# A change to a kernel

A Trainium2 kernel in raw Bass. Each change is traced through the code before it is run; then its result is given, and at the end why.

## The inputs

From the reference program:

~~~python
D_MODEL = 1024
BATCH = 1
SEQ = 512
DEPTH = 2
GRID_W = 64
CTX_LEN = 256
HEAD_DIM = 64
NA_HEADS = 4
NA_WIN_R = 8
NA_WIN_C = 16
NA_QCB = 16
NA_BAND = 32
FNET_GROUPS = 4
FNET_GROUP_DIM = 64
SWA_HEADS = 4
SWA_KV_HEADS = 2
SWA_WINDOW = 128
SWA_BLOCK = 128
HGRN_HEADS = 4
HGRN_DK = 64
HGRN_DV = 64
HGRN_CHUNK = 64
ROPE_THETA = 10000.0
EPS = 1e-6
W_A = NA_HEADS * HEAD_DIM
W_B = FNET_GROUPS * FNET_GROUP_DIM
W_C = SWA_HEADS * HEAD_DIM
W_C_KV = SWA_KV_HEADS * HEAD_DIM
W_DK = HGRN_HEADS * HGRN_DK
W_DV = HGRN_HEADS * HGRN_DV
D_MIX = W_A + W_B + W_C + W_DV
IN_SPLITS = (W_A, W_A, W_A, W_B, W_C, W_C_KV, W_C_KV, W_DK, W_DK, W_DK, W_DV, W_DV)
D_IN = sum(IN_SPLITS)
D_FF = -(-8 * D_MODEL // (3 * 256)) * 256
kernel_name = "hybrid_natten_fnet_swa_hgrn2_dit"
F32 = jnp.float32
_drawn_inputs = setup_inputs
def setup_inputs(seed: int = 0) -> dict:
    key = jax.random.key(seed)
    ks = jax.random.split(key, 20)
    nrm = lambda k, shape, s: jax.random.normal(k, shape, F32) * s
    return {
        'x': nrm(ks[0], (BATCH, SEQ, D_MODEL), 1.0),
        'c': nrm(ks[1], (BATCH, D_MODEL), 1.0),
        'ctx': nrm(ks[2], (BATCH, CTX_LEN, D_MODEL), 1.0),
        'c_ctx': nrm(ks[3], (D_MODEL,), 1.0),
        'w_ada': nrm(ks[4], (DEPTH, D_MODEL, 6 * D_MODEL), 0.5 * D_MODEL ** -0.5),
        'b_ada': nrm(ks[5], (DEPTH, 6 * D_MODEL), 0.02),
        'g_pre_mix': 1.0 + nrm(ks[6], (DEPTH, D_MODEL), 0.1),
        'g_post_mix': 1.0 + nrm(ks[7], (DEPTH, D_MODEL), 0.1),
        'g_pre_ffn': 1.0 + nrm(ks[8], (DEPTH, D_MODEL), 0.1),
        'g_post_ffn': 1.0 + nrm(ks[9], (DEPTH, D_MODEL), 0.1),
        'w_in': nrm(ks[10], (DEPTH, D_MODEL, D_IN), D_MODEL ** -0.5),
        'w_out': nrm(ks[11], (DEPTH, D_MIX, D_MODEL), D_MIX ** -0.5),
        'na_rpb': nrm(ks[12], (DEPTH, NA_HEADS, 2 * NA_WIN_R - 1, 2 * NA_WIN_C - 1), 0.2),
        'w_fnet': nrm(ks[13], (DEPTH, W_B, W_B), W_B ** -0.5),
        'swa_sink': nrm(ks[14], (DEPTH, SWA_HEADS), 1.0),
        'hgrn_lb_logits': nrm(ks[15], (2, DEPTH, W_DK), 1.0),
        'hgrn_norm_g': 1.0 + nrm(ks[16], (DEPTH, W_DV), 0.1),
        'w_ffn_in': nrm(ks[17], (DEPTH, D_MODEL, 2 * D_FF), D_MODEL ** -0.5),
        'w_ffn_out': nrm(ks[18], (DEPTH, D_FF, D_MODEL), D_FF ** -0.5),
    }
def setup_inputs(seed=0):
    import zlib
    import numpy as np
    out = dict(_drawn_inputs(seed))
    spreads = {}
    factors = {'na_rpb': 8.0, 'swa_sink': 8.0, 'hgrn_lb_logits': 3.341}
    for name, (base, spread) in spreads.items():
        noise = np.random.default_rng([zlib.crc32(name.encode()), seed]).standard_normal(out[name].shape)
        drawn = base * np.exp(spread * noise) if base else spread * noise
        out[name] = __import__('jax').numpy.asarray(drawn.astype(out[name].dtype))
    for name, factor in factors.items():
        out[name] = (out[name] * factor).astype(out[name].dtype)
    return out
~~~

## The kernel

This version passes the check below. Parts that the changes do not touch are left out, as marked.

~~~python
from contextlib import ExitStack
import numpy as np
import concourse.bass as bass
from concourse import mybir
from concourse.alu_op_type import AluOpType as ALU
ACT = mybir.ActivationFunctionType
AX_X = mybir.AxisListType.X
F32 = mybir.dt.float32
F32R = mybir.dt.float32r
U8 = mybir.dt.uint8
P = 128
D = 1024
NC = D // P
LAT, CTX = 512, 256
TOK = LAT + CTX
DEPTH = 2
DFF = 2816
GRID_W, ROWS = 64, LAT // 64
HD = 64
EPS = 1e-6
NEG = -1e30
SCALE = HD ** -0.5
KA, VA, KS, VS, FF, FB, IV, QA, UB, QS, QD, GD = 0, 2, 4, 5, 6, 8, 10, 12, 14, 16, 18, 20
N_PROJ, N_PROJ_CTX = 22, 12
FFN_CHUNKS = (8, 8, 6)
N_OUT = NC
SH1, SC1, GT1, SH2, SC2, GT2 = (NC * i for i in range(6))
N_ADA = 6 * NC
ADA_FIRST = (SC1 + NC) // 2
G_PRE_MIX, G_POST_MIX, G_PRE_FFN, G_POST_FFN = range(4)
RPB_W = 64
RPB_PAD = 16
BAND = 32
BAND0 = (0, 8, 24, 32)
LEVELS = 7
KEYS = 640
STREAMS = ((0, LAT, 0), (LAT, TOK, 1))
def tile_counts(layer):
    g = layer * 49
    at = {"proj": g}
    g += N_PROJ // 2
    at["wout"] = g
    g += N_OUT // 2
    for p, kc in enumerate(FFN_CHUNKS):
        at["in", p] = g
        g += kc
        at["out", p] = g
        g += N_OUT // 2
    at["end"] = g
    return at
N_PAIRS = tile_counts(DEPTH - 1)["end"]
def backwards(ap):
    dims = [list(d) for d in ap.ap]
    step, n = dims[-1]
    return bass.AP(ap.tensor, ap.offset + step * (n - 1), dims[:-1] + [[-step, n]])
def attention_plan(kind, layer):
    return [(True, t) for t in range(4)] + ([(False, t) for t in range(2)] if layer < DEPTH - 1 else [])
def hybrid_kernel(nc, xT, cvec, wstream, adaT, badaT, gT, rpb, wf, sink, lbT, hgT, dftL, dftC, dftD, rotm,
                  rope, swamask, namask, lvmask, sqc, out):
    with ExitStack() as ctx:
        def sem(name):
            return ctx.enter_context(nc.semaphore(name))
        top = [(nc.sbuf_base + 63) // 64 * 64]
        ctx.enter_context(nc.sbuf_tensor("arena", [P, 212_600], U8))
        def region(nbytes):
            top[0] += nbytes
            return top[0] - nbytes
        def at(name, shape, dt, base, off=0):
            return nc.alloc_sbuf_tensor_at(name, shape, dt, offset=base + off)
        CH = TOK * 4
        r_x, r_h, r_big, r_f = region(NC * CH), region(2 * NC * CH), region(N_PROJ * CH), region(NC * CH)
        r_w, r_ada, r_cb = region(3 * 2 * D * 4), region(2 * D * 4), region(2 * D * 4)
# ... lines 73 to 81 left out
        tmp = at("tmp", [P, 2, TOK], F32, r_big, 18 * CH)
        lnms = at("lnms", [P, TOK], F32, r_big, 20 * CH)
        rstd = at("rstd", [P, TOK], F32, r_big, 21 * CH)
        f_t = at("f_t", [P, NC, TOK], F32, r_f)
        raw = at("raw", [P, 2, D], F32, r_w)
        w_hi = at("w_hi", [P, 2, NC, P], F32R, r_w, 2 * D * 4)
        w_lo = at("w_lo", [P, 2, NC, P], F32R, r_w, 4 * D * 4)
        ada_0 = [at("ada_0a", [P, 12, D], F32, r_big), at("ada_0b", [P, 4, D], F32, r_f)]
        ada_w = at("ada_w", [P, 2, D], F32, r_ada)
        c_b = at("c_b", [P, 2, D], F32, r_cb)
        small_top = [0]
        def small(name, shape, dt=F32):
            n = int(np.prod(shape[1:])) * (4 if dt == F32 else 1)
            small_top[0] += (n + 31) // 32 * 32
            assert small_top[0] <= 5700
            return at(name, shape, dt, r_sm, small_top[0] - (n + 31) // 32 * 32)
        consts = small("consts", [P, 3, P])
        ones, ident, blockones = consts[:, 0], consts[:, 1], consts[:, 2]
        ada_c = [small(f"ada_c{l}", [P, N_ADA, 2]) for l in range(DEPTH)]
# ... lines 101 to 153 left out
        ps = [ctx.enter_context(nc.psum_tensor(f"ps{i}", [P, 1024], F32)) for i in range(4)]
        ps_out = [ps[3][:, 0:512], ps[3][:, 512:1024]]
        ps_v = ps[2][:, 512:1024]
        raw_ld = [sem(f"raw_loaded{u}") for u in range(2)]
        w_hi_done, w_lo_done = sem("w_hi_done"), sem("w_lo_done")
        blk_done = sem("block_product_done")
        bank_free = [sem(f"block_bank_free{u}") for u in range(2)]
# ... lines 161 to 192 left out
        def by_pair(name):
            return [sem(f"{name}{p}") for p in range(2)]
# ... lines 195 to 202 left out
        TP = [tile_counts(l) for l in range(DEPTH)]
        full = [l < DEPTH - 1 for l in range(DEPTH)]
        width = [TOK if f else LAT for f in full]
        MIXERS = 4
# ... lines 207 to 213 left out
        def totals(p, i, off):
            if i == 0:
                return u_t[:, FF + p, 0:1], 2 * TOK
            return ha[p][:, 0, off:off + 1], TOK
        def turned(rows, m, blocks):
            step, n = rows.ap[1]
            return bass.AP(rows.tensor, rows.offset, [list(rows.ap[0]), [step + m, 2], [2 * m, blocks], [1, m]])
        def first_units(k):
            return ada_0[0][:, 2 * k:2 * k + 2] if k < 6 else ada_0[1][:, 2 * k - 12:2 * k - 10]
        @block.sync
        def _(sp):
            for v in range(2):
                sp.dma_start(c_b[:, v], bass.AP(cvec.tensor, v * D, [[0, P], [1, D]])).then_inc(s_cin, 16)
            for k in range(ADA_FIRST):
                if k == ADA_FIRST // 2 + 1:
                    sp.wait_ge(x_ld[0], 16)
                sp.dma_start(first_units(k), adaT[2 * k:2 * k + 2].rearrange("u p d -> p u d")).then_inc(ada_0_ld[k], 16)
                if k == ADA_FIRST // 2:
                    for u in range(2):
                        sp.dma_start(raw[:, u], wstream[u]).then_inc(raw_ld[u], 16)
            def stream(g0, g1):
                with sp.Fori(g0, g1) as g:
                    for u in range(2):
                        sp.wait_ge(w_lo_done, 2 * g + (u - 1))
                        sp.dma_start(raw[:, u], wstream[2 * g + u]).then_inc(raw_ld[u], 16)
            def mixer_tables(l):
                sp.wait_ge(blk_done, 2 * TP[l]["wout"])
                sp.dma_start(na_m[:], namask).then_inc(na_mask, 16)
                for cb in range(4):
                    if cb == 2:
                        sp.wait_ge(mix_done, MIXERS * l + 1)
                        sp.dma_start(sw_r[:], rotm).then_inc(rope_ld, 16)
                        sp.dma_start(sw_cs[:], rope).then_inc(rope_ld, 16)
                    if cb >= 2:
                        sp.wait_ge(na_bias, 4 * l + cb - 1)
                    for rq in range(ROWS):
                        off = (l * 15 + 7 - rq) * 4 * RPB_W + BAND0[cb] - 16 * cb + RPB_PAD
                        src = bass.AP(rpb.tensor, off, [[1, 16], [RPB_W, 4 * ROWS], [1, BAND]])
                        dst = na_r[16 * rq:16 * rq + 16, cb % 2].rearrange("p (n c) -> p n c", c=BAND)
                        sp.dma_start(dst, src).then_inc(na_ld[cb % 2], 16)
                sp.wait_ge(mix_done, MIXERS * l + 2)
                sp.dma_start(sw_m[:], swamask).then_inc(at_ld, 16)
                sp.dma_start(hmask_f[:], lvmask).then_inc(hg_ld, 16)
            first = 1
            for l in range(DEPTH):
                stream(first, TP[l]["wout"] + 2)
                mixer_tables(l)
                first = TP[l]["wout"] + 2
            stream(first, N_PAIRS)
            outT = out.rearrange("(c p) t -> p c t", p=P)
            for c in range(0, NC, 2):
                sp.wait_ge(x_upd, 2 * DEPTH * NC - NC + c + 2)
                sp.dma_start(outT[:, c:c + 2], x[:, c:c + 2, 0:LAT]).then_inc(s_out, 16)
            sp.wait_ge(s_out, 16 * NC // 2)
        @block.gpsimd
        def _(pool):
            def ada_loads(p0, n):
                with pool.Fori(p0, p0 + n) as q:
                    for u in range(2):
                        pool.wait_ge(ada_done, 4 * q + (2 * u - 1))
                        pool.dma_start(ada_w[:, u], adaT[2 * q + (2 * ADA_FIRST + u)]).then_inc(ada_ld[u], 16)
            chain = [0]
            def link(ins):
                chain[0] += 1
                ins.then_inc(pool_chain, 1)
                pool.wait_ge(pool_chain, chain[0])
            def squares(g0, b0, n, T):
                for b in range(b0, min(b0 + n, N_OUT - 1)):
                    pool.wait_ge(bank_free[b % 2], g0 + b // 2 + 2)
                    f = f_t[:, b, 0:T]
                    link(pool.tensor_tensor(sq[:, 1 if b == 0 else 0, 0:T], f, f, ALU.mult))
                    if b:
                        link(pool.tensor_tensor(sq[:, 1, 0:T], sq[:, 1, 0:T], sq[:, 0, 0:T], ALU.add))
                    if b == N_OUT - 2:
                        pool.sem_inc(sq_sum, 1)
            def hgrn_queries(l):
                T = width[l]
# ... lines 291 to 299 left out
                for i in range(LEVELS):
                    m = 1 << i
                    nq = T // (2 * m)
                    for p in range(2):
# ... lines 304 to 309 left out
                        a = bass.AP(a.tensor, a.offset + rows + 1, [list(a.ap[0]), [-rows - 1, 2], [2, nq], [0, m]])
                        pool.tensor_tensor(q, q, a, ALU.mult).then_inc(hg_q[p], 1)
                    if i:
                        off += TOK // m
# ... lines 314 to 380 left out
        def _(act):
            chain = [0]
            def link(ins):
                chain[0] += 1
                ins.then_inc(act_chain, 1)
                act.wait_ge(act_chain, chain[0])
            def split_hi(g, u):
                act.wait_ge(raw_ld[u], 16 * g + 32)
                act.wait_ge(blk_done, 2 * g + (u + 1))
                act.activation(w_hi[:, u].rearrange("p c n -> p (c n)"), raw[:, u], ACT.Copy).then_inc(w_hi_done, 1)
            def copy_phase(g0, n, dst, b0, T):
                with act.Fori(0, n) as i:
                    for u in range(2):
                        act.wait_ge(blk_done, 2 * i + (2 * g0 + u + 1))
                        act.activation(dst[:, 2 * i + (b0 + u), 0:T], ps[u][:, 0:T], ACT.Copy)\
                           .then_inc(bank_free[u], 1)
                        split_hi(i + g0, u)
            def splits_only(g0, n, last):
                if n - last > 0:
                    with act.Fori(0, n - last) as i:
                        for u in range(2):
                            split_hi(i + g0, u)
            def ffn_in(g0, n, T):
                with act.Fori(0, n) as i:
                    act.wait_ge(blk_done, 2 * i + (2 * g0 + 1))
                    act.wait_ge(bank_free[1], i + (g0 + 1))
                    act.activation(tmp[:, 0, 0:T], ps[0][:, 0:T], ACT.Silu).then_inc(bank_free[0], 1)
                    split_hi(i + g0, 0)
                    split_hi(i + g0, 1)
                    act.wait_ge(bank_free[1], i + (g0 + 2))
                    act.activation(hid_hi[:, i, 0:T], tmp[:, 1, 0:T], ACT.Copy).then_inc(hid_hi_done, 1)
            nsq, nn = [0], [0]
            def mean_square(src, T, ready):
                for c in range(NC):
                    ready(c)
                    if nsq[0] >= 2:
                        act.wait_ge(sq_used, nsq[0] - 1)
                    act.activation(sq[:, c % 2, 0:T], src[:, c, 0:T], ACT.Square).then_inc(sq_ready, 1)
                    nsq[0] += 1
                inverse_root(T)
            def inverse_root(T):
                act.wait_ge(sq_used, nsq[0])
                link(act.activation(lnms[:, 0:T], ps[2][:, 0:T], ACT.Ln, bias=eps_c[:, 0:1], scale=1.0 / D))
                act.activation(rstd[:, 0:T], lnms[:, 0:T], ACT.Exp, scale=-0.5).then_inc(rstd_ready, 1)
            def late_mean_square(T):
                act.activation(lnms[:, 0:T], f_t[:, NC - 1, 0:T], ACT.Square).then_inc(sq_ready, 1)
                nsq[0] += 1
                inverse_root(T)
            def pre_norm(T, ready):
                mean_square(x, T, ready)
                for c in range(NC):
                    for lo, hi, v in STREAMS[:2 if T == TOK else 1]:
                        act.wait_ge(scaled, nn[0] + 1)
                        nn[0] += 1
                        act.activation(h_hi[:, c, lo:hi], tmp[:, c % 2, lo:hi], ACT.Identity,
                                       bias=col_sh[:, c, v:v + 1]).then_inc(hhi_ready, 1)
            def attention(kind, l):
                tiles = attention_plan(kind, l)
                u0 = unit0[kind, l]
                U = 4 * len(tiles)
# ... lines 441 to 444 left out
                for s in range(U + 2):
                    if s >= 2:
# ... lines 447 to 449 left out
                        if u0 + v >= 2:
                            act.wait_ge(at_pv, u0 + v - 1)
                        act.activation(pt_sb[:, v % 2, 0:n], ps[2][:, 0:n], ACT.Copy).then_inc(at_tc, 1)
                    if s < U:
                        n = (384 if kind == "swa" else 256) * tiles[s // 4][0] + 256
# ... lines 455 to 471 left out
            for l in range(DEPTH):
# ... lines 473 to 484 left out
                for j in range(T // P):
                    act.wait_ge(fn_a, sum(width[:l]) // P + j + 1)
                    act.activation(fn_ab[:, j], ps[j % 2][:, 0:512], ACT.Copy).then_inc(fn_abe, 1)
                for blk in (QD, QD + 1, GD, GD + 1):
                    act.activation(u_t[:, blk, 0:T], u_t[:, blk, 0:T], ACT.Silu)
# ... lines 490 to 498 left out
                for p in range(2):
                    for d in range(2):
                        act.wait_ge(hg_kt[p], 2 * l + d + 1)
                        act.activation(hkt[p][:, d], ps[2 * p + d][:, 0:TOK], ACT.Copy).then_inc(hg_ktc[p], 1)
                for p in range(2):
                    act.wait_ge(hg_o[p], l + 1)
# ... lines 505 to 511 left out
                for c in range(NC):
                    act.activation(h_hi[:, c, 0:T], f_t[:, c, 0:T], ACT.Copy).then_inc(hhi_ready, 1)
                copy_phase(tp["wout"], N_OUT // 2, f_t, 0, T)
                act.wait_ge(bank_free[0], tp["wout"] + N_OUT // 2 + 1)
                act.wait_ge(bank_free[1], tp["wout"] + N_OUT // 2 + 1)
                late_mean_square(T)
                pre_norm(T, lambda c: act.wait_ge(x_upd, 2 * l * NC + c + 1))
                for p, kc in enumerate(FFN_CHUNKS):
                    ffn_in(tp["in", p], kc, T)
                    if p == 0:
                        copy_phase(tp["out", p], N_OUT // 2, f_t, 0, T)
                    else:
                        last = l == DEPTH - 1 and p == len(FFN_CHUNKS) - 1
                        splits_only(tp["out", p], N_OUT // 2, last)
                act.wait_ge(bank_free[0], tp["end"] + 1)
                act.wait_ge(bank_free[1], tp["end"] + 1)
                late_mean_square(T)
        @block.tensor
        def _(pe):
            def passes(u, k, rhs_hi, rhs_lo, kc, T):
                for w, r, first, last in ((w_hi, rhs_hi, k == 0, False), (w_hi, rhs_lo, False, False),
                                          (w_lo, rhs_hi, False, k == kc - 1)):
                    for lo, hi, _ in STREAMS[:2 if T == TOK else 1]:
                        mm = pe.matmul(ps[u][:, lo:hi], w[:, u, k], r[:, k, lo:hi], start=first, stop=last)
                return mm
            def product_phase(g0, n, rhs_hi, rhs_lo, kc, T, ready=None):
                if ready:
                    for u in range(2):
                        pe.wait_ge(w_lo_done, 2 * g0 + u + 1)
                        pe.wait_ge(bank_free[u], g0 + 1)
                    for k in range(kc):
                        ready(k)
                        for u in range(2):
                            mm = passes(u, k, rhs_hi, rhs_lo, kc, T)
                            if k == kc - 1:
                                mm.then_inc(blk_done, 1)
                with pe.Fori(1 if ready else 0, n) as i:
                    for u in range(2):
                        pe.wait_ge(w_lo_done, 2 * i + (2 * g0 + u + 1))
                        pe.wait_ge(bank_free[u], i + (g0 + 1))
                        for k in range(kc):
                            mm = passes(u, k, rhs_hi, rhs_lo, kc, T)
                        mm.then_inc(blk_done, 1)
            nsq = [0]
            def mean_square(T):
                for c in range(NC):
                    pe.wait_ge(sq_ready, nsq[0] + 1)
                    for lo, hi, _ in STREAMS[:2 if T == TOK else 1]:
                        mm = pe.matmul(ps[2][:, lo:hi], ones, sq[:, c % 2, lo:hi], start=c == 0, stop=c == NC - 1)
                    mm.then_inc(sq_used, 1)
                    nsq[0] += 1
            late = [0]
            def late_mean_square(T):
                late[0] += 1
                for j, (ready, count, src) in enumerate(((sq_sum, late[0], sq[:, 1]), (sq_ready, nsq[0] + 1, lnms))):
                    pe.wait_ge(ready, count)
                    for lo, hi, _ in STREAMS[:2 if T == TOK else 1]:
                        mm = pe.matmul(ps[2][:, lo:hi], ones, src[:, lo:hi], start=j == 0, stop=j == 1)
                mm.then_inc(sq_used, 1)
                nsq[0] += 1
            def fourier(l):
                T = width[l]
# ... lines 574 to 598 left out
            def attention(kind, l):
                tiles = attention_plan(kind, l)
                u0, t0 = unit0[kind, l], tile0[kind, l]
                U = 4 * len(tiles)
                L = 384 if kind == "swa" else 256
                def queries(t, h):
                    lat, i = tiles[t]
                    if kind == "na":
                        return na_q[:, i % 2, h // 2, h % 2] if lat else na_qc[:, h // 2, h % 2, P * i:P * i + P]
                    o = P * i if lat else LAT + P * i
                    return qz[:, h % 2, h // 2, o:o + P]
# ... lines 610 to 628 left out
                def transposes(v):
                    n = L * tiles[v // 4][0] + 256
                    pe.wait_ge(at_q, u0 + v + 1)
                    if u0 + v >= 1:
                        pe.wait_ge(at_tc, u0 + v)
                    for j in range(n // P):
                        o = KEYS - n + P * j
                        mm = pe.transpose(ps[2][:, P * j:P * j + P], p_sb[:, v % 3, o:o + P], ident)
                    mm.then_inc(at_t, 1)
# ... lines 638 to 658 left out
                def band_v(i):
                    pe.wait_ge(na_st, 5 * l + i + 2)
                    pe.wait_ge(nv_c, 5 * l + i + 1)
                    for j in range(2):
                        for p in range(2):
                            mm = pe.transpose(ps_v[:, 256 * j + P * p:256 * j + P * p + P],
                                              na_vs[:, i % 2, p, P * j:P * j + P], ident)
                    mm.then_inc(nv_t, 1)
# ... lines 667 to 695 left out
            def level_products(p, i, T):
                m = 1 << i
                for c in range(T // P):
                    for e in range(2):
                        for j in range(2):
                            r = slice(64 * j, 64 * j + 64)
                            q = hq[p][r, e, P * c:P * c + P].rearrange("p (n two m) -> p n two m", two=2, m=m)[:, :, e]
                            o = e * T // 2 + 64 * c
                            mm = pe.matmul(ps[2 * p + j][:, o:o + 64].rearrange("p (n m) -> p n m", m=m),
                                           hk[p][r, 1 - e, P * c:P * c + P], q, start=True, stop=True)
                return mm
            def hgrn(l):
                T = width[l]
# ... lines 709 to 764 left out
            def chunks_split(parts):
                base = hh[0]
                hh[0] += NC * parts
                return lambda k: pe.wait_ge(hlo_ready, base + (k + 1) * parts)
            for l in range(DEPTH):
                tp, T = TP[l], width[l]
# ... lines 771 to 779 left out
                for u in range(2):
                    pe.wait_ge(bank_free[u], tp["wout"] + 1)
                fourier(l)
                attention("na", l)
# ... lines 784 to 796 left out
        def _(dve):
            chain = [0]
            def link(ins):
                chain[0] += 1
                ins.then_inc(dve_chain, 1)
                dve.wait_ge(dve_chain, chain[0])
            def split_lo(g, u):
                dve.wait_ge(w_hi_done, 2 * g + (u + 3))
                dve.tensor_tensor(w_lo[:, u].rearrange("p c n -> p (c n)"), raw[:, u],
                                  w_hi[:, u].rearrange("p c n -> p (c n)").bitcast(F32), ALU.subtract)\
                   .then_inc(w_lo_done, 1)
            def ada_pair(q, l, ql):
                dve.wait_ge(ada_copied, q + 1)
                for u in range(2):
                    dve.wait_ge(ada_ld[u], 16 * q + 16)
                    for v in range(2):
                        dve.wait_ge(ada_done, 4 * q + (2 * u + v + 1))
                        dve.tensor_tensor_reduce(ps[3][:], ada_w[:, u], c_b[:, v], 1.0, 0.0, ALU.mult, ALU.add,
                                                 ada_t[:, u, v:v + 1]).then_inc(ada_done, 1)
                dve.wait_ge(ada_done, 4 * q + 5)
                dst = ada_c[l][:].rearrange("p n v -> p (n v)")[:, bass.ds(4 * ql, 4)]
                dve.tensor_copy(dst, ada_t[:].rearrange("p u v -> p (u v)")).then_inc(ada_copied, 1)
            def lo_phase(g0, n, ada=None, add=False, T=TOK, last=False):
                def body(i, split):
                    for u in range(2):
                        if add:
                            dve.wait_ge(blk_done, 2 * i + (2 * g0 + u + 1))
                            dst = f_t[:, 2 * i + u, 0:T]
                            dve.tensor_tensor(dst, dst, ps[u][:, 0:T], ALU.add).then_inc(bank_free[u], 1)
                        if split:
                            split_lo(i + g0, u)
                    if ada:
                        ada_pair(i + ada[0], ada[1], i + ada[2])
                with dve.Fori(0, n - last) as i:
                    body(i, True)
                if last:
                    body(n - 1, False)
            def ffn_in(g0, q0, n, T, ada=None):
                with dve.Fori(0, n) as i:
                    split_lo(i + g0, 0)
                    dve.wait_ge(blk_done, 2 * i + (2 * g0 + 2))
                    dve.wait_ge(bank_free[0], i + (g0 + 2))
                    dve.wait_ge(hid_lo_done, i + (q0 + 1))
                    dve.wait_ge(hid_hi_done, i + (q0 + 1))
                    dve.tensor_tensor(tmp[:, 1, 0:T], tmp[:, 0, 0:T], ps[1][:, 0:T], ALU.mult)\
                       .then_inc(bank_free[1], 1)
                    split_lo(i + g0, 1)
                    dve.wait_ge(hid_hi_done, i + (q0 + 2))
                    dve.tensor_tensor(hid_lo[:, i, 0:T], tmp[:, 1, 0:T], hid_hi[:, i, 0:T].bitcast(F32),
                                      ALU.subtract).then_inc(hid_lo_done, 1)
                    if ada:
                        ada_pair(i + ada[0], ada[1], i + ada[2])
            def cols(l, chunk0, dst):
                b = bada[:, l, chunk0:chunk0 + NC].unsqueeze(2).to_broadcast([P, NC, 2])
                link(dve.tensor_tensor(dst[:], ada_c[l][:, chunk0:chunk0 + NC], b, ALU.add))
            def gain(l, which):
                return gcol[:, l, which].unsqueeze(2).to_broadcast([P, NC, 2])
            nrs, nhi, nlo, nm, nx = [0], [0], [0], [0], [0]
            def pre_norm(l, sh, sc, g, T):
# ... lines 856 to 861 left out
                for c in range(NC + 1):
                    if c >= 2:
                        dve.wait_ge(hlo_ready, nlo[0])
                    if c < NC:
                        for lo, hi, v in st:
                            dve.scalar_tensor_tensor(tmp[:, c % 2, lo:hi], x[:, c, lo:hi], col_gs[:, c, v:v + 1],
                                                     rstd[:, lo:hi], ALU.mult, ALU.mult).then_inc(scaled, 1)
                    if c:
                        for lo, hi, v in st:
# ... lines 871 to 873 left out
                            dve.scalar_tensor_tensor(h_lo[:, c - 1, lo:hi], tmp[:, (c - 1) % 2, lo:hi],
                                                     col_sh[:, c - 1, v:v + 1], h_hi[:, c - 1, lo:hi].bitcast(F32),
                                                     ALU.add, ALU.subtract).then_inc(hlo_ready, 1)
                dve.wait_ge(hlo_ready, nlo[0])
            def post_norm(l, gt, g, T):
                cols(l, gt, col_gg)
                link(dve.tensor_tensor(col_gg[:], col_gg[:], gain(l, g), ALU.mult))
                nrs[0] += 1
                dve.wait_ge(rstd_ready, nrs[0])
                st = STREAMS[:2 if T == TOK else 1]
                for c in range(NC + 1):
                    if c < NC:
                        for lo, hi, v in st:
                            dve.scalar_tensor_tensor(f_t[:, c, lo:hi], f_t[:, c, lo:hi], col_gg[:, c, v:v + 1],
                                                     rstd[:, lo:hi], ALU.mult, ALU.mult).then_inc(pn_m, 1)
                    if c:
                        dve.wait_ge(pn_m, nm[0] + c * len(st))
                        dve.tensor_tensor(x[:, c - 1, 0:T], x[:, c - 1, 0:T], f_t[:, c - 1, 0:T], ALU.add)\
                           .then_inc(x_upd, 1)
                nm[0] += NC * len(st)
                nx[0] += NC
                dve.wait_ge(x_upd, nx[0])
            def attention(kind, l):
                tiles = attention_plan(kind, l)
                u0, t0 = unit0[kind, l], tile0[kind, l]
                U = 4 * len(tiles)
                L = 384 if kind == "swa" else 256
                f0 = 0 if kind == "na" else 4
                def band_bias(cb):
                    if cb >= 2:
                        dve.wait_ge(at_n, u0 + 4 * (cb - 1))
                    dve.wait_ge(na_ld[cb % 2], 16 * ROWS * (2 * l + cb // 2 + 1))
                    for h in range(4):
                        v = na_b[:, 4 * (cb % 2) + h].rearrange("p (r c) -> p r c", c=BAND)
                        m = na_m[:, cb].unsqueeze(1).to_broadcast([P, ROWS, BAND])
                        r = na_r[:, cb % 2].rearrange("p (r h c) -> p r h c", r=ROWS, h=4)[:, :, h]
                        ins = dve.scalar_tensor_tensor(v, r, 1.0 / SCALE, m, ALU.mult, ALU.add)
                    ins.then_inc(na_bias, 1)
                    dve.wait_ge(na_bias, 4 * l + cb + 1)
# ... lines 913 to 938 left out
                def normalise(v):
                    n = L * tiles[v // 4][0] + 256
                    dve.wait_ge(at_p, u0 + v + 1)
                    if u0 + v:
                        dve.wait_ge(at_q, u0 + v)
                    link(dve.reciprocal(rinv[:], sums[:, v % 4:v % 4 + 1]))
                    p = p_sb[:, v % 3, KEYS - n:KEYS]
                    dve.tensor_scalar(p, p, rinv[:], None, ALU.mult).then_inc(at_q, 1)
# ... lines 947 to 997 left out
            def hgrn(l):
                T = width[l]
# ... lines 1000 to 1069 left out
            def gate_bounds():
                dve.tensor_scalar(sink8[:], sinks[:], 1.0 / SCALE, None, ALU.mult)
                link(dve.tensor_tensor(lb[:], lbc[:, :, 0], lbc[:, :, 1], ALU.max))
                for j in range(2):
                    ins = dve.tensor_tensor(lbt[:, j], lbc[:, :, j], lb[:], ALU.subtract)
                ins.then_inc(consts_done, 1)
                dve.wait_ge(consts_done, 3)
                link(dve.tensor_tensor(lb1[:], lbt[:, 0], lbt[:, 1], ALU.add))
                link(dve.reciprocal(lb1[:], lb1[:]))
                link(dve.tensor_tensor(lb[:], lbt[:, 1], lb1[:], ALU.mult))
                link(dve.tensor_tensor(lb1[:], lbt[:, 0], lb1[:], ALU.mult))
# ... lines 1081 to 1092 left out
            for u in range(2):
                dve.wait_ge(w_hi_done, u + 1)
                dve.tensor_tensor(w_lo[:, u].rearrange("p c n -> p (c n)"), raw[:, u],
                                  w_hi[:, u].rearrange("p c n -> p (c n)").bitcast(F32), ALU.subtract)\
                   .then_inc(w_lo_done, 1)
            dve.wait_ge(s_in, 16 * 6)
            for k in range(2):
                dve.wait_ge(x_ld[k], 16)
            dve.wait_ge(ada_0_done, 4 * ADA_FIRST)
            for l in range(DEPTH):
# ... lines 1103 to 1110 left out
                for u in range(2):
                    dve.wait_ge(bank_free[u], tp["wout"] + 1)
                for b in range(2):
                    dve.wait_ge(fn_t, 2 * l + b + 1)
# ... lines 1115 to 1122 left out
                for c in range(NC):
# ... lines 1124 to 1126 left out
                    dve.tensor_tensor(h_lo[:, c, 0:T], f_t[:, c, 0:T], h_hi[:, c, 0:T].bitcast(F32),
                                      ALU.subtract).then_inc(hlo_ready, 1)
                lo_phase(tp["wout"], N_OUT // 2, ada=(12, 0, 20) if l == 0 else None)
                if l == 0:
# ... lines 1131 to 1133 left out
                for p, kc in enumerate(FFN_CHUNKS):
                    a = (16 + 12 * p, 1, 12 * p) if l == 0 and p < 2 else None
                    ffn_in(tp["in", p], l * 22 + sum(FFN_CHUNKS[:p]), kc, T, a)
                    a = (24 + 12 * p, 1, 12 * p + 8) if l == 0 and p < 2 else None
                    lo_phase(tp["out", p], N_OUT // 2, ada=a, add=p > 0, T=T,
                             last=l == DEPTH - 1 and p == len(FFN_CHUNKS) - 1)
                post_norm(l, GT2, G_POST_FFN, T)
ORDER = ((4, 5, 0, 1, 2, 3), (5, 4, 3, 2, 1, 0))
def _tile(w):
    t = np.zeros((P, NC, P), w.dtype)
    t[:, :w.shape[0] // P] = w.reshape(-1, P, P).transpose(1, 0, 2)
    return t.reshape(P, NC * P)
# ... lines 1146 to 1154 left out
        for kc in FFN_CHUNKS:
# ... lines 1156 to 1163 left out
    def dft(n):
        a = 2 * np.pi * (np.outer(np.arange(n), np.arange(n)) % n) / n
        t = np.stack([np.cos(a), -np.sin(a)], 1) / np.sqrt(n * HD)
        return t.reshape(n // P, P, 2, n).transpose(1, 0, 2, 3).astype(f)
# ... lines 1168 to 1171 left out
    first = d % 32 < 16
# ... lines 1173 to 1197 left out
def kernel(x, c, ctx, c_ctx, w_ada, b_ada, g_pre_mix, g_post_mix, g_pre_ffn, g_post_ffn, w_in, w_out, na_rpb, w_fnet,
# ... lines 1199 to 1218 left out
    args = {k: nc.dram_tensor(f"in_{k}", arrays[f"in_{k}"].shape, mybir.dt.from_np(arrays[f"in_{k}"].dtype),
                              kind="ExternalInput").ap() for k in a}
    out = nc.dram_tensor("out_xT", (D, LAT), F32, kind="ExternalOutput").ap()
# ... lines 1222 to 1225 left out
~~~

## The check

Each version is built for the chip and then run in the instruction-level simulator with its race detector on. The run must end, and the outputs must be finite and agree with the reference within bounds. A version can fail by a data race, a semaphore race, a deadlock, NaN or inf, wrong values, a read of memory that it has not written, or a refusal by the build. The simulator fills memory that was never written with NaN and refuses most reads of bytes that still belong to an earlier tile.

## Change 1, to the kernel above

~~~diff
--- before.py
+++ after.py
@@ -23,6 +23,7 @@
 KA, VA, KS, VS, FF, FB, IV, QA, UB, QS, QD, GD = 0, 2, 4, 5, 6, 8, 10, 12, 14, 16, 18, 20
 N_PROJ, N_PROJ_CTX = 22, 12
 FFN_CHUNKS = (8, 8, 6)
+RING = 3
 N_OUT = NC
 SH1, SC1, GT1, SH2, SC2, GT2 = (NC * i for i in range(6))
 N_ADA = 6 * NC
@@ -35,6 +36,7 @@
 LEVELS = 7
 KEYS = 640
 STREAMS = ((0, LAT, 0), (LAT, TOK, 1))
+HALF = TOK // 2
 def tile_counts(layer):
     g = layer * 49
     at = {"proj": g}
@@ -49,10 +51,17 @@
     at["end"] = g
     return at
 N_PAIRS = tile_counts(DEPTH - 1)["end"]
+N_TILES = 2 * N_PAIRS
 def backwards(ap):
     dims = [list(d) for d in ap.ap]
     step, n = dims[-1]
     return bass.AP(ap.tensor, ap.offset + step * (n - 1), dims[:-1] + [[-step, n]])
+def pieces(T):
+    return ((0, HALF, 0), (HALF, TOK, 512)) if T == TOK else ((0, LAT, 0),)
+def product_of(bank, T):
+    return bank[:].rearrange("p (b t) -> p b t", b=2)[:, :, 0:HALF] if T == TOK else bank[:, 0:LAT]
+def as_product(row, T):
+    return row.rearrange("p (b t) -> p b t", b=2) if T == TOK else row
 def attention_plan(kind, layer):
     return [(True, t) for t in range(4)] + ([(False, t) for t in range(2)] if layer < DEPTH - 1 else [])
 def hybrid_kernel(nc, xT, cvec, wstream, adaT, badaT, gT, rpb, wf, sink, lbT, hgT, dftL, dftC, dftD, rotm,
@@ -83,9 +92,9 @@
         lnms = at("lnms", [P, TOK], F32, r_big, 20 * CH)
         rstd = at("rstd", [P, TOK], F32, r_big, 21 * CH)
         f_t = at("f_t", [P, NC, TOK], F32, r_f)
-        raw = at("raw", [P, 2, D], F32, r_w)
-        w_hi = at("w_hi", [P, 2, NC, P], F32R, r_w, 2 * D * 4)
-        w_lo = at("w_lo", [P, 2, NC, P], F32R, r_w, 4 * D * 4)
+        raw = at("raw", [P, RING, D], F32, r_w)
+        w_lo = at("w_lo", [P, RING, NC, P], F32R, r_w)
+        w_hi = at("w_hi", [P, RING, NC, P], F32R, r_w, RING * D * 4)
         ada_0 = [at("ada_0a", [P, 12, D], F32, r_big), at("ada_0b", [P, 4, D], F32, r_f)]
         ada_w = at("ada_w", [P, 2, D], F32, r_ada)
         c_b = at("c_b", [P, 2, D], F32, r_cb)
@@ -154,7 +163,7 @@
         ps = [ctx.enter_context(nc.psum_tensor(f"ps{i}", [P, 1024], F32)) for i in range(4)]
         ps_out = [ps[3][:, 0:512], ps[3][:, 512:1024]]
         ps_v = ps[2][:, 512:1024]
-        raw_ld = [sem(f"raw_loaded{u}") for u in range(2)]
+        raw_ld = [sem(f"raw_loaded{u}") for u in range(RING)]
         w_hi_done, w_lo_done = sem("w_hi_done"), sem("w_lo_done")
         blk_done = sem("block_product_done")
         bank_free = [sem(f"block_bank_free{u}") for u in range(2)]
@@ -229,13 +238,12 @@
                     sp.wait_ge(x_ld[0], 16)
                 sp.dma_start(first_units(k), adaT[2 * k:2 * k + 2].rearrange("u p d -> p u d")).then_inc(ada_0_ld[k], 16)
                 if k == ADA_FIRST // 2:
-                    for u in range(2):
+                    for u in range(RING):
                         sp.dma_start(raw[:, u], wstream[u]).then_inc(raw_ld[u], 16)
-            def stream(g0, g1):
-                with sp.Fori(g0, g1) as g:
-                    for u in range(2):
-                        sp.wait_ge(w_lo_done, 2 * g + (u - 1))
-                        sp.dma_start(raw[:, u], wstream[2 * g + u]).then_inc(raw_ld[u], 16)
+            def stream(k0, k1):
+                for k in range(k0, k1):
+                    sp.wait_ge(blk_done, k - RING + 1)
+                    sp.dma_start(raw[:, k % RING], wstream[k]).then_inc(raw_ld[k % RING], 16)
             def mixer_tables(l):
                 sp.wait_ge(blk_done, 2 * TP[l]["wout"])
                 sp.dma_start(na_m[:], namask).then_inc(na_mask, 16)
@@ -254,12 +262,12 @@
                 sp.wait_ge(mix_done, MIXERS * l + 2)
                 sp.dma_start(sw_m[:], swamask).then_inc(at_ld, 16)
                 sp.dma_start(hmask_f[:], lvmask).then_inc(hg_ld, 16)
-            first = 1
+            first = RING
             for l in range(DEPTH):
-                stream(first, TP[l]["wout"] + 2)
+                stream(first, 2 * TP[l]["wout"] + RING)
                 mixer_tables(l)
-                first = TP[l]["wout"] + 2
-            stream(first, N_PAIRS)
+                first = 2 * TP[l]["wout"] + RING
+            stream(first, N_TILES)
             outT = out.rearrange("(c p) t -> p c t", p=P)
             for c in range(0, NC, 2):
                 sp.wait_ge(x_upd, 2 * DEPTH * NC - NC + c + 2)
@@ -268,7 +276,7 @@
         @block.gpsimd
         def _(pool):
             def ada_loads(p0, n):
-                with pool.Fori(p0, p0 + n) as q:
+                for q in range(p0, p0 + n):
                     for u in range(2):
                         pool.wait_ge(ada_done, 4 * q + (2 * u - 1))
                         pool.dma_start(ada_w[:, u], adaT[2 * q + (2 * ADA_FIRST + u)]).then_inc(ada_ld[u], 16)
@@ -384,29 +392,28 @@
                 chain[0] += 1
                 ins.then_inc(act_chain, 1)
                 act.wait_ge(act_chain, chain[0])
-            def split_hi(g, u):
-                act.wait_ge(raw_ld[u], 16 * g + 32)
-                act.wait_ge(blk_done, 2 * g + (u + 1))
-                act.activation(w_hi[:, u].rearrange("p c n -> p (c n)"), raw[:, u], ACT.Copy).then_inc(w_hi_done, 1)
+            def split_hi(k):
+                if k < N_TILES:
+                    act.wait_ge(raw_ld[k % RING], 16 * (k // RING + 1))
+                    act.activation(w_hi[:, k % RING].rearrange("p c n -> p (c n)"), raw[:, k % RING], ACT.Copy)\
+                       .then_inc(w_hi_done, 1)
             def copy_phase(g0, n, dst, b0, T):
-                with act.Fori(0, n) as i:
-                    for u in range(2):
-                        act.wait_ge(blk_done, 2 * i + (2 * g0 + u + 1))
-                        act.activation(dst[:, 2 * i + (b0 + u), 0:T], ps[u][:, 0:T], ACT.Copy)\
-                           .then_inc(bank_free[u], 1)
-                        split_hi(i + g0, u)
-            def splits_only(g0, n, last):
-                if n - last > 0:
-                    with act.Fori(0, n - last) as i:
-                        for u in range(2):
-                            split_hi(i + g0, u)
+                for b in range(2 * n):
+                    k = 2 * g0 + b
+                    split_hi(k + 2)
+                    act.wait_ge(blk_done, k + 1)
+                    act.activation(dst[:, b0 + b, 0:T], ps[b % 2][:, 0:T], ACT.Copy).then_inc(bank_free[b % 2], 1)
+            def splits_only(g0, n):
+                for b in range(2 * n):
+                    split_hi(2 * g0 + b + 2)
             def ffn_in(g0, n, T):
-                with act.Fori(0, n) as i:
-                    act.wait_ge(blk_done, 2 * i + (2 * g0 + 1))
+                for i in range(n):
+                    k = 2 * (g0 + i)
+                    split_hi(k + 2)
+                    act.wait_ge(blk_done, k + 1)
                     act.wait_ge(bank_free[1], i + (g0 + 1))
                     act.activation(tmp[:, 0, 0:T], ps[0][:, 0:T], ACT.Silu).then_inc(bank_free[0], 1)
-                    split_hi(i + g0, 0)
-                    split_hi(i + g0, 1)
+                    split_hi(k + 3)
                     act.wait_ge(bank_free[1], i + (g0 + 2))
                     act.activation(hid_hi[:, i, 0:T], tmp[:, 1, 0:T], ACT.Copy).then_inc(hid_hi_done, 1)
             nsq, nn = [0], [0]
@@ -521,18 +528,18 @@
                     if p == 0:
                         copy_phase(tp["out", p], N_OUT // 2, f_t, 0, T)
                     else:
-                        last = l == DEPTH - 1 and p == len(FFN_CHUNKS) - 1
-                        splits_only(tp["out", p], N_OUT // 2, last)
+                        splits_only(tp["out", p], N_OUT // 2)
                 act.wait_ge(bank_free[0], tp["end"] + 1)
                 act.wait_ge(bank_free[1], tp["end"] + 1)
                 late_mean_square(T)
         @block.tensor
         def _(pe):
-            def passes(u, k, rhs_hi, rhs_lo, kc, T):
+            def passes(tile, k, rhs_hi, rhs_lo, kc, T):
+                u, slot = tile % 2, tile % RING
                 for w, r, first, last in ((w_hi, rhs_hi, k == 0, False), (w_hi, rhs_lo, False, False),
                                           (w_lo, rhs_hi, False, k == kc - 1)):
-                    for lo, hi, _ in STREAMS[:2 if T == TOK else 1]:
-                        mm = pe.matmul(ps[u][:, lo:hi], w[:, u, k], r[:, k, lo:hi], start=first, stop=last)
+                    for lo, hi, at in pieces(T):
+                        mm = pe.matmul(ps[u][:, at:at + hi - lo], w[:, slot, k], r[:, k, lo:hi], start=first, stop=last)
                 return mm
             def product_phase(g0, n, rhs_hi, rhs_lo, kc, T, ready=None):
                 if ready:
@@ -542,16 +549,15 @@
                     for k in range(kc):
                         ready(k)
                         for u in range(2):
-                            mm = passes(u, k, rhs_hi, rhs_lo, kc, T)
+                            mm = passes(2 * g0 + u, k, rhs_hi, rhs_lo, kc, T)
                             if k == kc - 1:
                                 mm.then_inc(blk_done, 1)
-                with pe.Fori(1 if ready else 0, n) as i:
-                    for u in range(2):
-                        pe.wait_ge(w_lo_done, 2 * i + (2 * g0 + u + 1))
-                        pe.wait_ge(bank_free[u], i + (g0 + 1))
-                        for k in range(kc):
-                            mm = passes(u, k, rhs_hi, rhs_lo, kc, T)
-                        mm.then_inc(blk_done, 1)
+                for b in range(2 if ready else 0, 2 * n):
+                    pe.wait_ge(w_lo_done, 2 * g0 + b + 1)
+                    pe.wait_ge(bank_free[b % 2], b // 2 + (g0 + 1))
+                    for k in range(kc):
+                        mm = passes(2 * g0 + b, k, rhs_hi, rhs_lo, kc, T)
+                    mm.then_inc(blk_done, 1)
             nsq = [0]
             def mean_square(T):
                 for c in range(NC):
@@ -800,11 +806,12 @@
                 chain[0] += 1
                 ins.then_inc(dve_chain, 1)
                 dve.wait_ge(dve_chain, chain[0])
-            def split_lo(g, u):
-                dve.wait_ge(w_hi_done, 2 * g + (u + 3))
-                dve.tensor_tensor(w_lo[:, u].rearrange("p c n -> p (c n)"), raw[:, u],
-                                  w_hi[:, u].rearrange("p c n -> p (c n)").bitcast(F32), ALU.subtract)\
-                   .then_inc(w_lo_done, 1)
+            def split_lo(k):
+                if k < N_TILES:
+                    dve.wait_ge(w_hi_done, k + 1)
+                    dve.tensor_tensor(w_lo[:, k % RING].rearrange("p c n -> p (c n)"), raw[:, k % RING],
+                                      w_hi[:, k % RING].rearrange("p c n -> p (c n)").bitcast(F32), ALU.subtract)\
+                       .then_inc(w_lo_done, 1)
             def ada_pair(q, l, ql):
                 dve.wait_ge(ada_copied, q + 1)
                 for u in range(2):
@@ -814,33 +821,30 @@
                         dve.tensor_tensor_reduce(ps[3][:], ada_w[:, u], c_b[:, v], 1.0, 0.0, ALU.mult, ALU.add,
                                                  ada_t[:, u, v:v + 1]).then_inc(ada_done, 1)
                 dve.wait_ge(ada_done, 4 * q + 5)
-                dst = ada_c[l][:].rearrange("p n v -> p (n v)")[:, bass.ds(4 * ql, 4)]
+                dst = ada_c[l][:].rearrange("p n v -> p (n v)")[:, 4 * ql:4 * ql + 4]
                 dve.tensor_copy(dst, ada_t[:].rearrange("p u v -> p (u v)")).then_inc(ada_copied, 1)
-            def lo_phase(g0, n, ada=None, add=False, T=TOK, last=False):
-                def body(i, split):
+            def lo_phase(g0, n, ada=None, add=False, T=TOK):
+                for i in range(n):
                     for u in range(2):
+                        k = 2 * (g0 + i) + u
+                        split_lo(k + 2)
                         if add:
-                            dve.wait_ge(blk_done, 2 * i + (2 * g0 + u + 1))
+                            dve.wait_ge(blk_done, k + 1)
                             dst = f_t[:, 2 * i + u, 0:T]
                             dve.tensor_tensor(dst, dst, ps[u][:, 0:T], ALU.add).then_inc(bank_free[u], 1)
-                        if split:
-                            split_lo(i + g0, u)
                     if ada:
                         ada_pair(i + ada[0], ada[1], i + ada[2])
-                with dve.Fori(0, n - last) as i:
-                    body(i, True)
-                if last:
-                    body(n - 1, False)
             def ffn_in(g0, q0, n, T, ada=None):
-                with dve.Fori(0, n) as i:
-                    split_lo(i + g0, 0)
-                    dve.wait_ge(blk_done, 2 * i + (2 * g0 + 2))
+                for i in range(n):
+                    k = 2 * (g0 + i)
+                    split_lo(k + 2)
+                    dve.wait_ge(blk_done, k + 2)
                     dve.wait_ge(bank_free[0], i + (g0 + 2))
                     dve.wait_ge(hid_lo_done, i + (q0 + 1))
                     dve.wait_ge(hid_hi_done, i + (q0 + 1))
                     dve.tensor_tensor(tmp[:, 1, 0:T], tmp[:, 0, 0:T], ps[1][:, 0:T], ALU.mult)\
                        .then_inc(bank_free[1], 1)
-                    split_lo(i + g0, 1)
+                    split_lo(k + 3)
                     dve.wait_ge(hid_hi_done, i + (q0 + 2))
                     dve.tensor_tensor(hid_lo[:, i, 0:T], tmp[:, 1, 0:T], hid_hi[:, i, 0:T].bitcast(F32),
                                       ALU.subtract).then_inc(hid_lo_done, 1)
@@ -1135,8 +1139,7 @@
                     a = (16 + 12 * p, 1, 12 * p) if l == 0 and p < 2 else None
                     ffn_in(tp["in", p], l * 22 + sum(FFN_CHUNKS[:p]), kc, T, a)
                     a = (24 + 12 * p, 1, 12 * p + 8) if l == 0 and p < 2 else None
-                    lo_phase(tp["out", p], N_OUT // 2, ada=a, add=p > 0, T=T,
-                             last=l == DEPTH - 1 and p == len(FFN_CHUNKS) - 1)
+                    lo_phase(tp["out", p], N_OUT // 2, ada=a, add=p > 0, T=T)
                 post_norm(l, GT2, G_POST_FFN, T)
 ORDER = ((4, 5, 0, 1, 2, 3), (5, 4, 3, 2, 1, 0))
 def _tile(w):
~~~

### Trace

1. The hunks, in order.
- Constants `RING = 3`, `HALF = 384` and `N_TILES = 2 * N_PAIRS` are added.
- Helpers `pieces`, `product_of` and `as_product` are added.
- `raw` and `w_lo` become three slots on the same bytes at `r_w`; `w_hi` gets three slots at `RING * D * 4`.
- `raw_ld` grows to three semaphores.
- SP preloads three tiles; `stream` counts tiles, waits on `blk_done`, and its bounds become tile numbers.
- `ada_loads` is unrolled.
- ACT: `split_hi(k)`, `copy_phase`, `splits_only` and `ffn_in` are unrolled, with `split_hi(k + 2)` moved before `act.wait_ge(blk_done, k + 1)` in `copy_phase` and `ffn_in`.
- PE: `passes` takes a tile number and places columns by `pieces`; the product loop is unrolled.
- DVE: `split_lo(k)`, `ada_pair`, `lo_phase` and `ffn_in` are unrolled; the `last` argument goes.

2. Space at `r_w`. The region is `3 * 2 * D * 4` = 24,576 bytes. `raw` and `w_lo` share bytes 0 to 12,287; `w_hi` takes 12,288 to 24,575. The sum is exact and the arena does not grow.

3. Does `w_lo` on top of `raw` destroy data still needed? `split_lo(k)` reads `raw[:, k % RING]` and `w_hi` of that slot, and writes the same offsets at the same element size. A `tensor_tensor` has no 2x_2P mode and the offsets are the same, so neither the halved streams of that mode nor any displaced overlap arises. The earlier reader of `raw`, ACT, finishes before `dve.wait_ge(w_hi_done, k + 1)` passes. The in-place subtraction is ordered.

4. Can a load overwrite a slot in use? `stream` has `sp.wait_ge(blk_done, k - RING + 1)`.
- k = 3: slot 0, waits for 1, which is tile 0's product.
- k = 50: slot 2, waits for 48, which is tile 47's product.
- k = 195, the last (`N_PAIRS` = 98, `N_TILES` = 196): slot 0, waits for 193, which is tile 192's product.

Each product has read both `w_hi` and `w_lo` of its slot. The Trainium skill's TensorE page says matmuls complete in program order, so the increment on a tile's last matmul covers the earlier ones. ACT no longer waits on `blk_done` before writing `w_hi`, but its `raw_ld` wait follows a load that itself waited for tile k-3. That closes the removed wait.

5. Load counts. `raw_ld[k % RING] >= 16 * (k // RING + 1)`: tile 0 needs 16, tile 3 needs 32 on slot 0, and tile 195 needs 1056 on slot 0. A slot's next load is issued only after the previous tile's product, hence after its ACT wait. Two loads never share one semaphore in flight.

6. Split numbering. The DVE prologue writes `w_lo` for tiles 0 and 1. ACT's corresponding prologue is left out; the old numbering shows two splits there as well. `copy_phase` and `lo_phase` split k+2; the two `ffn_in` split k+2 and k+3 for each pair. For pair 0 these are tiles 2 and 3, and for the last pair 196 and 197, dropped by `if k < N_TILES`. ACT and DVE agree on the order, and every tile is split once.

7. Can the moved splits lock up? Before awaiting tile k, ACT waits for load k+2, which needs product k-1. In `ffn_in`, `split_hi(k + 3)` needs the load gated by product k; ACT has already waited for `blk_done` k+1. At a mixer, SP has loaded through tile `2 * wout + 2`, whose gate is `blk_done >= 2 * wout`. The splits through `2 * wout + 1` are therefore available, and `mixer_tables` starts with that same `blk_done` value. No cycle appears.

8. Where does PE now put a product? `pieces(768)` is `((0, 384, 0), (384, 768, 512))`. Tokens 0 to 383 go to PSUM columns 0 to 383, and tokens 384 to 767 to columns 512 to 895. Each output is 384 fp32 columns and stays in one 2 KiB bank, so the matmul is legal. Both pieces of the first pass have `start` set, each in its own bank, so neither clears the other's bits. For T = 512 there is one piece at 0, as before.

9. Do the readers follow that layout? `product_of(bank, T)` would select columns 0 to 383 and 512 to 895, and `as_product` would shape the other operand. Looking for their calls:
- `copy_phase`: `act.activation(dst[:, b0 + b, 0:T], ps[b % 2][:, 0:T], ACT.Copy)`.
- ACT `ffn_in`: `act.activation(tmp[:, 0, 0:T], ps[0][:, 0:T], ACT.Silu)`.
- DVE `ffn_in`: `tmp[:, 0, 0:T], ps[1][:, 0:T], ALU.mult`.
- `lo_phase`: `dst, dst, ps[u][:, 0:T], ALU.add`.

None calls either helper, and the diff changes no other reader. With T = 768 each reads columns 0 to 767.

10. Follow one tile in layer 0, where `width[0]` = TOK. `copy_phase(tp["wout"], N_OUT // 2, f_t, 0, T)` runs with T = 768. Destination tokens 0 to 383 are right. Tokens 384 to 511 receive columns 384 to 511, which this product did not write. Tokens 512 to 767 receive columns 512 to 767, which hold tokens 384 to 639. Tokens 640 to 767, in columns 768 to 895, are never fetched. So 128 latent columns are foreign bytes and the context columns are shifted by 128. `post_norm` adds `f_t` into `x` for those latents, and `out` takes `x[:, c, 0:LAT]`, so the damage reaches the output.

11. What are the foreign bytes? Before the `wout` phase, PE's Fourier products fill `ps[j % 2][:, 0:512]`, as ACT's `fn_ab` copy shows, so columns 384 to 511 then hold older finite results. For the first projection the call and any earlier use of `ps[0]` and `ps[1]` are in left-out lines. The printed `bank_free >= g0 + 1` at g0 = 0 shows that some step releases these banks before tile 0, without showing what it wrote. If those columns had never been written, the failure would be a read of unwritten memory or NaN.

12. Remaining places. `4 * ql:4 * ql + 4` equals the old dynamic slice, and `ada_loads` keeps its counts. In `passes` the loop name `at` shadows the allocator only locally. `bank_free` still gets one increment per product per bank, and readers and PE remain ordered by `blk_done` and `bank_free`, so the mismatched columns are not a race.

13. Weighing. The ring, aliasing and counts hold. The certain fault is the split PSUM layout written by PE against four flat `0:T` readers in layer 0. It meets every schedule with no missing ordering. The forecast is finite but wrong values, with an unwritten read or NaN as the alternative if nothing fills the gap columns before the first projection.

Verdict before the run: it gives wrong values (chance of passing: 3 in 100).

### Result

The version read memory that it had not written, or went out of bounds.

~~~text
RuntimeError: Attempt to read data for psum tensor ps0 (id: 1) accessed memory that's partially uninitialized
~~~

## Why change 1 failed

Another version passed the same check. Against the failing version:

~~~diff
--- before.py
+++ after.py
@@ -402,7 +402,8 @@
                     k = 2 * g0 + b
                     split_hi(k + 2)
                     act.wait_ge(blk_done, k + 1)
-                    act.activation(dst[:, b0 + b, 0:T], ps[b % 2][:, 0:T], ACT.Copy).then_inc(bank_free[b % 2], 1)
+                    act.activation(as_product(dst[:, b0 + b, 0:T], T), product_of(ps[b % 2], T), ACT.Copy)\
+                       .then_inc(bank_free[b % 2], 1)
             def splits_only(g0, n):
                 for b in range(2 * n):
                     split_hi(2 * g0 + b + 2)
@@ -412,7 +413,8 @@
                     split_hi(k + 2)
                     act.wait_ge(blk_done, k + 1)
                     act.wait_ge(bank_free[1], i + (g0 + 1))
-                    act.activation(tmp[:, 0, 0:T], ps[0][:, 0:T], ACT.Silu).then_inc(bank_free[0], 1)
+                    act.activation(as_product(tmp[:, 0, 0:T], T), product_of(ps[0], T), ACT.Silu)\
+                       .then_inc(bank_free[0], 1)
                     split_hi(k + 3)
                     act.wait_ge(bank_free[1], i + (g0 + 2))
                     act.activation(hid_hi[:, i, 0:T], tmp[:, 1, 0:T], ACT.Copy).then_inc(hid_hi_done, 1)
@@ -831,7 +833,8 @@
                         if add:
                             dve.wait_ge(blk_done, k + 1)
                             dst = f_t[:, 2 * i + u, 0:T]
-                            dve.tensor_tensor(dst, dst, ps[u][:, 0:T], ALU.add).then_inc(bank_free[u], 1)
+                            dve.tensor_tensor(as_product(dst, T), as_product(dst, T), product_of(ps[u], T), ALU.add)\
+                               .then_inc(bank_free[u], 1)
                     if ada:
                         ada_pair(i + ada[0], ada[1], i + ada[2])
             def ffn_in(g0, q0, n, T, ada=None):
@@ -842,8 +845,8 @@
                     dve.wait_ge(bank_free[0], i + (g0 + 2))
                     dve.wait_ge(hid_lo_done, i + (q0 + 1))
                     dve.wait_ge(hid_hi_done, i + (q0 + 1))
-                    dve.tensor_tensor(tmp[:, 1, 0:T], tmp[:, 0, 0:T], ps[1][:, 0:T], ALU.mult)\
-                       .then_inc(bank_free[1], 1)
+                    dve.tensor_tensor(as_product(tmp[:, 1, 0:T], T), as_product(tmp[:, 0, 0:T], T), product_of(ps[1], T),
+                                      ALU.mult).then_inc(bank_free[1], 1)
                     split_lo(k + 3)
                     dve.wait_ge(hid_hi_done, i + (q0 + 2))
                     dve.tensor_tensor(hid_lo[:, i, 0:T], tmp[:, 1, 0:T], hid_hi[:, i, 0:T].bitcast(F32),
~~~

`passes` now places a product by `pieces(T)`. For T = 768 these are `((0, 384, 0), (384, 768, 512))`, so PE writes columns 0 to 383 and 512 to 895 of a bank pair. The readers still take columns 0 to 767 flat, 128 of which (384 to 511) the product never writes. The message says just that of `ps0`: "partially uninitialized". It names no instruction. The first reader is likely the ACT copy of tile 0 in layer 0's projection, `act.activation(dst[:, b0 + b, 0:T], ps[b % 2][:, 0:T], ACT.Copy)`. That call is in left-out lines.

Hunk 1 cures that copy. `product_of` selects the two written blocks and `as_product` gives the 768 destination columns the shape of two by 384. Hunks 2, 3 and 4 do the same for the Silu, the add and the multiply. This is a cure: every reader now fetches the tokens that PE put there.

The rule that decides it here, that a read such as this ACT copy's must find written bytes, comes from the check and the message. On a chip (not run) nothing would object, yet harm follows. The Trainium skill's PSUM page says nothing resets data within a process, so columns 384 to 511 give whatever stood there. The code also puts later tokens 128 places off and never fetches tokens 640 to 767.

The trace in hindsight. Steps 8 and 9 found the cause; the failure class was wrong. Step 10 followed `copy_phase(tp["wout"], N_OUT // 2, f_t, 0, T)`, and step 11 filled the gap columns with "older finite results" from Fourier. That is not the first product. `tile_counts` puts `at["proj"] = g` first, and the PE loop calls `fourier(l)` after the projection, just before `attention("na", l)`, so Fourier's writes come too late for tile 0. The printed use of PSUM that belongs to the first norm is `ps[2]` in `mean_square`, and `ada_pair`, whose printed calls stand in `lo_phase` and `ffn_in`, writes `ps[3][:]`; no printed line fills `ps[0]` before tile 0, though part of the start-up is left out. Step 11 named the unwritten read, but step 13 ranked the later wrong values above it, against the rule of what is met first. The counts in steps 2 to 7 recount correctly. The wrong values of step 10 are the same fault downstream, and the passing version does not have it.

To carry over. When a producer's PSUM columns are moved so that a gap opens, check that every reader takes the new layout, and judge the failure at the first product in run order, when the gap may never have been written.
